# A change to a kernel

A Trainium2 kernel in raw Bass. Each change is traced through the code before it is run; then its result is given, and at the end why.

## The inputs

From the reference program:

~~~python
D_MODEL = 1024
BATCH = 1
SEQ = 512
DEPTH = 1
PLE_DIM = 256
RMS_EPS = 1e-6
RWKV_HEADS = 8
RWKV_HEAD_DIM = 64
RWKV_WIDTH = RWKV_HEADS * RWKV_HEAD_DIM
DECAY_LORA = 64
AAA_LORA = 64
GATE_LORA = 128
GN_EPS = 64e-5
RWKV_COLS = 3 * RWKV_WIDTH + DECAY_LORA + AAA_LORA + GATE_LORA
DIFF_HEADS = 4
DIFF_HEAD_DIM = 64
DIFF_QK_WIDTH = DIFF_HEADS * 2 * DIFF_HEAD_DIM
DIFF_V_DIM = 2 * DIFF_HEAD_DIM
DIFF_V_WIDTH = DIFF_HEADS * DIFF_V_DIM
DIFF_COLS = 2 * DIFF_QK_WIDTH + DIFF_V_WIDTH
ROPE_THETA = 10000.0
Q_BLOCK = 128
GATE_COLS = 2 * D_MODEL
IN_COLS = RWKV_COLS + DIFF_COLS + GATE_COLS
N_GROUPS = 4
EXPERTS_PER_GROUP = 8
N_EXPERTS = N_GROUPS * EXPERTS_PER_GROUP
TOP_K = 2
EXPERT_FF = 512
ROW_BLOCK = 128
DEPTH_2 = 2
GRID_W = 64
CTX_LEN = 256
EPS = 1e-6
N_MOD = 6
A_HEADS = 8
A_KV_HEADS = 2
A_GROUP = A_HEADS // A_KV_HEADS
A_HEAD_DIM = 64
A_WIDTH = A_HEADS * A_HEAD_DIM
A_KV_WIDTH = A_KV_HEADS * A_HEAD_DIM
A_SCALE = A_HEAD_DIM ** -0.5
B_GROUPS = 4
def setup_inputs(seed=0):
    out = dict(first_inputs(seed))
    for name, value in second_inputs(seed + 1).items():
        if name != "x":
            out[name + "_2"] = value
    return out
def setup_inputs(seed=0):
    import zlib
    import numpy as np
    out = dict(_drawn_inputs(seed))
    spreads = {}
    factors = {'rwkv_ln_b': 4.137,
     'lambda_k1': 2.88,
     'lambda_q2': 3.226,
     'lambda_k2': 4.467,
     'b_group': 3.788,
     'b_expert_router': 3.394,
     'norm_ple': 2.911,
     'norm_mix_g_2': 2.849,
     'a_q_gain_2': 8.0,
     'a_k_gain_2': 8.0,
     'pool_scale_2': 3.295,
     'na_rel_bias_2': 5.908,
     'moe_b_group_2': 36.584,
     'moe_b_expert_2': 28.186}
    for name, (base, spread) in spreads.items():
        noise = np.random.default_rng([zlib.crc32(name.encode()), seed]).standard_normal(out[name].shape)
        drawn = base * np.exp(spread * noise) if base else spread * noise
        out[name] = jnp.asarray(drawn.astype(out[name].dtype))
    for name, factor in factors.items():
        out[name] = (out[name] * factor).astype(out[name].dtype)
    return out
~~~

## The kernel

This version passes the check below. Parts that the changes do not touch are left out, as marked.

~~~python
import math
from contextlib import ExitStack
import numpy as np
import concourse.bass as bass
from concourse import mybir
ALU = mybir.AluOpType
ACT = mybir.ActivationFunctionType
AX = mybir.AxisListType
F32 = mybir.dt.float32
F32R = mybir.dt.float32r
I32 = mybir.dt.int32
U32 = mybir.dt.uint32
P = 128
D = 1024
KD = D // P
SEQ = 512
CTXL = 256
XT0 = CTXL // P
NT = SEQ // P
NTA = NT + XT0
# ... lines 21 to 28 left out
NE = 32
FF = 512
KF = FF // P
NG = 4
# ... lines 33 to 35 left out
HALF = P // 2
TOKS = 4
FIRST = {(NT, False): (17, 2), (NTA, True): (14, 4), (NT, True): (15, 3)}
# ... lines 39 to 59 left out
T_END = T_KEYP + 1
# ... lines 61 to 73 left out
        for step in range(NE):
# ... lines 75 to 80 left out
        for step in range(len(self.fixed), NE):
# ... lines 82 to 116 left out
    halves = 2 * (p % HALF) + p // HALF
# ... lines 118 to 151 left out
class Scope:
    used = []
# ... lines 154 to 166 left out
    def sb(self, name, shape, dt=F32):
        return self.stack.enter_context(self.nc.sbuf_tensor(f"{self.name}_{name}", shape, dt, side=self.side))
# ... lines 169 to 172 left out
    def sem(self, name):
        self.sems.append(self.nc.alloc_semaphore(f"{self.name}_{name}"))
        return self.sems[-1]
# ... lines 176 to 179 left out
        self.eng, self.sem, self.n = eng, sem, 0
# ... lines 181 to 193 left out
def bc_row(ap, n):
    return ap.rearrange("(a n) -> a n", a=1).to_broadcast([P, n])
def norm_phase(nc, name, xs, tab, gain, hT=None, htok=None, mods=None, ahead=None, columns=None, mix=None, out=None):
    n = len(xs)
    with Scope(nc, name) as s:
        kinds = []
# ... lines 200 to 206 left out
        which = [[k for k, m in enumerate(kinds) if m is mods[t]][0] for t in range(n)]
# ... lines 208 to 213 left out
        H = htok if htok is not None else s.sb("h", [P, n, D])
        sq = s.sb("sq", [P, D])
        ss = s.sb("ss", [P, 3, n])
        pt = [s.ps(f"pt{i}", 2) for i in range(2)]
        ssq_done, ms_done, root_done, h_done = (s.sem(k) for k in ("ssq", "ms", "root", "h"))
        t_done, evac_a, evac_v, v_own = (s.sem(k) for k in ("t", "eva", "evv", "vown"))
# ... lines 220 to 336 left out
        self.raw = [s.sb(f"{name}first{i}", [P, 1, 512]) for i in range(count)]
        self.raw_in = [s.sem(f"{name}first{i}") for i in range(count)]
# ... lines 339 to 351 left out
    index = {j: i for i, j in enumerate(jobs)}
# ... lines 353 to 363 left out
        first = ahead.raw if ahead else []
        raw = first + [s.sb(f"raw{i}", [P, 1, 512]) for i in range(RAW - len(first))]
        w = [s.pair(f"w{i}", [P, 1, 512]) for i in range(RING)]
        banks = [s.ps(f"acc{i}") for i in range(BANKS)]
        raw_in = (ahead.raw_in if ahead else []) + [s.sem(f"raw{i}") for i in range(RAW - len(first))]
        hi_done, lo_done, mm_done, own, pre_in = (s.sem(k) for k in ("hi", "lo", "mm", "own", "pre"))
# ... lines 370 to 447 left out
def linear(lhs, nk, tiles, W, cols, evac, on="v", behind=None):
    return dict(lhs=lhs, nk=nk, tiles=tiles, W=W, cols=cols, evac=evac, on=on, behind=behind)
def transpose_phase(nc, name, src, nt, nk, dst, tab, ahead=None):
    G = min(nk, 4)
# ... lines 452 to 454 left out
        t_done, hi_done, lo_done = s.sem("t"), s.sem("hi"), s.sem("lo")
# ... lines 456 to 484 left out
def heads_phase(nc, name, tab, items, T, pool=None, clear=None):
    with Scope(nc, name) as s:
# ... lines 487 to 495 left out
        loaded, sq_done, summed, ss_done, root_done, y_done, t_done, evac, evac_lo = (
            s.sem(k) for k in ("ld", "sq", "sum", "ss", "root", "y", "t", "evac", "evlo"))
        pair = isinstance(items[0]["dst"](items[0]["tiles"][0]), tuple)
        own = s.sem("own")
# ... lines 500 to 519 left out
        def _(v):
# ... lines 521 to 525 left out
                link(v.tensor_scalar(gains[i][:, :], gains[i][:, :], it["scale"], None, ALU.mult))
# ... lines 527 to 554 left out
            for j, (i, t) in enumerate(jobs):
# ... lines 556 to 563 left out
                root = st2[:, j, 0:h].rearrange("p (h e) -> p h e", e=2).unsqueeze(3).to_broadcast(full)
# ... lines 565 to 611 left out
def difference_phase(nc, name, tab, qT, kT, value, nlam, o, clear):
    jobs = [(h, t) for h in range(4) for t in range(NT)]
    nj = len(jobs)
    with Scope(nc, name) as s:
# ... lines 616 to 622 left out
        sm = s.sb("sum", [P, nj, 2])
        rs = s.sb("rsum", [P, nj, 2])
        share = s.sb("share", [P, nj])
        s_done, max_done, exp_done, mix_done, t_done, ev, pv_done, post_done, own = (
# ... lines 627 to 669 left out
        def _(act):
            for j in range(nj + 3):
                if j >= 3:
# ... lines 673 to 675 left out
                    act.activation(o[:, t, h * P:(h + 1) * P], psO[i % 2][:, 0:P], ACT.Copy,
                                   scale=rs[:, i, 0:1]).then_inc(post_done, 1)
# ... lines 678 to 714 left out
def attend_phase(nc, name, tab, slots, nk, start, prob, row, bias=None):
# ... lines 716 to 724 left out
    with Scope(nc, name) as s:
        psS = s.ps("score", 4)
        ring = [s.ps(f"turned{i}") for i in range(3)]
# ... lines 728 to 731 left out
        bs, on = row
        s_done = [s.sem(f"s{e}") for e in E]
        t_done, ev_done = ([s.sem(f"{k}{i}") for i in range(3)] for k in ("t", "ev"))
        max_done, exp_done, pv_done, rs_done, w_done, b_done, b_out, norm_done, oh_done, ol_done, own = (
# ... lines 736 to 789 left out
        def _(pe):
            def scores(p):
# ... lines 792 to 794 left out
                for n, (lo, width, key) in enumerate(sl["parts"]):
                    for z, (qz, kz) in enumerate(((0, 0), (0, 1), (1, 0))):
                        for e in E:
                            k = key(e)[kz]
                            to = psS[:, 1024 * e + lo:1024 * e + lo + width]
# ... lines 800 to 851 left out
        def _(act):
# ... lines 853 to 857 left out
            def exps(p, e):
# ... lines 859 to 865 left out
                act.activation(prob[2 * (p % 2) + e][:, 0:sl["n"]], psS[:, 1024 * e + start:1024 * e + start + sl["n"]], ACT.Exp,
                               scale=-1.0 if bias else 1.0, bias=nm[:, i:i + 1], accum_out=sm[:, i:i + 1]).then_inc(exp_done, 1)
# ... lines 868 to 905 left out
                v.tensor_tensor_reduce(near, near, sl["add"](inner[u % 2][e], edge[e]), 1.0, cm[:, i:i + 1], ALU.add, ALU.min,
                                       nm[:, i:i + 1]).then_inc(max_done, 1)
# ... lines 908 to 930 left out
def feature_phase(nc, name, hT, W, jobs, RAW=2, shift=None):
    RING, BANKS = 2, 4
    LATE = 2 if isinstance(jobs[0][3], tuple) else 1
    PARTS = 4
# ... lines 935 to 937 left out
    with Scope(nc, name) as s:
        raw = [s.sb(f"raw{i}", [P, KD, 256]) for i in range(RAW)]
        w = [s.pair(f"w{i}", [P, KD, 256]) for i in range(RING)]
        banks = [s.ps(f"acc{i}") for i in range(BANKS)]
        raw_in = [[s.sem(f"w{i}{j}") for j in range(PARTS)] for i in range(RAW)]
        hi_done, lo_done, mm_done, ev, ev_hi = (s.sem(k) for k in ("hi", "lo", "mm", "ev", "evh"))
        pair = isinstance(jobs[0][3], tuple)
# ... lines 945 to 1019 left out
                            v.tensor_scalar(keep[:, :], shift["rows"], -1.0, 1.0, ALU.mult, ALU.add).then_inc(kept, 1)
# ... lines 1021 to 1058 left out
def rwkv_prepare(nc, tab, rt, clear, pr, KR, BT, KDT, Vt, KDt, Bt, PC, bonus, gate):
# ... lines 1060 to 1063 left out
    with Scope(nc, "rr") as s:
# ... lines 1065 to 1071 left out
        low_done, lora_mm, lora_ev, sq_done, ss_mm, root_done, inv_done, wide_done, rn_done = (
# ... lines 1073 to 1075 left out
        t_done, t_ev, g_mm, g_ev, pc_done, v_own = (s.sem(k) for k in ("td", "te", "gm", "ge", "pc", "vo"))
# ... lines 1077 to 1079 left out
        def _(act):
# ... lines 1081 to 1091 left out
            def move(n):
# ... lines 1093 to 1095 left out
                act.activation(dst[:, :, i * P:(i + 1) * P], psT[n % 2][:, :].rearrange("p (t d) -> p t d", t=NT), ACT.Copy,
                               scale=(-1.0 if kind == "b" else 1.0)).then_inc(t_ev, 1)
# ... lines 1098 to 1225 left out
def rwkv_chunks(nc, tab, rtab, KR, BT, KDT, U):
    HALF = [slice(CH * q, CH * q + CH) for q in range(2)]
# ... lines 1228 to 1255 left out
    with Scope(nc, "ri") as s:
        G, BU, NB = 2, 8, 4
# ... lines 1258 to 1263 left out
        lt_done, m1, y_done, m2, x_done = ([s.sem(f"{k}{i}") for i in range(G)] for k in ("lt", "m1", "y", "m2", "x"))
# ... lines 1265 to 1269 left out
        def _(pool):
            for b, l in steps:
# ... lines 1272 to 1276 left out
                pool.tensor_tensor(LT[g][:, :, :], U[:, BU * b:BU * b + BU, 0, :], mask, ALU.mult).then_inc(lt_done[g], 1)
        @block.tensor
        def _(pe):
# ... lines 1280 to 1289 left out
            def first(b, l):
                g, n, _ = at(b, l)
                pe.wait_ge(lt_done[g], n + 1)
                pe.wait_ge(y_done[g], n)
                pe.wait_ge(x_done[g], n)
                for j in range(BU):
                    for r in HALF:
                        mm = pe.matmul(p1[g][r, j * CH:(j + 1) * CH], LT[g][r, j, :], X[g][r, 0, j, :], start=True, stop=True)
                mm.then_inc(m1[g], 1)
# ... lines 1299 to 1329 left out
        def _(v):
            eye = rtab[:, R_EYE:R_EYE + CH].unsqueeze(1).to_broadcast([P, BU, CH])
            for b, l in steps:
# ... lines 1333 to 1335 left out
                if l == 0:
                    v.wait_ge(lt_done[g], n + 1)
# ... lines 1338 to 1347 left out
def rwkv_scan(nc, tab, A, U, KR, Vt, KDt, Bt, PC, y, bonus, gate, GL, AG):
    HALF = [slice(CH * q, CH * q + CH) for q in range(2)]
    with Scope(nc, "rs") as s:
# ... lines 1351 to 1356 left out
        st_done, r_mm, r_ev, u_mm, u_ev, ys_mm, y_mm, y_ev, s_mm, own = (
            s.sem(k) for k in ("st", "rm", "re", "um", "ue", "ysm", "ym", "ye", "sm", "own"))
# ... lines 1359 to 1362 left out
        def _(sp):
            sp.dma_start(lw[:, :], bc_row(A["rwkv_ln_w"], RW)).then_inc(ld, 16)
            sp.dma_start(lb[:, :], bc_row(A["rwkv_ln_b"], RW)).then_inc(ld, 16)
# ... lines 1366 to 1461 left out
def rwkv_finish(nc, A, y, GL, AG, gate, nlam, lam_init):
    with Scope(nc, "rf") as s:
# ... lines 1464 to 1466 left out
        ld, dd, ee, cd, sd, ss, root, own = (s.sem(k) for k in ("ld", "dd", "ee", "cd", "sd", "ss", "root", "own"))
        block = s.block()
        @block.sync
        def _(sp):
            for i, n in enumerate(("lambda_q1", "lambda_k1", "lambda_q2", "lambda_k2")):
                sp.dma_start(r[:, i, :], bc_row(A[n], HD)).then_inc(ld, 16)
        @block.scalar
        def _(act):
# ... lines 1475 to 1477 left out
            act.wait_ge(ss, 1)
            act.activation(st[:, 2, :], st[:, 1, :], ACT.Sqrt).then_inc(root, 1)
# ... lines 1480 to 1482 left out
        def _(v):
            link = Chain(v, own)
# ... lines 1485 to 1488 left out
            for t, e in enumerate(every):
                v.tensor_reduce(st[:, 0, e], heads(y, t), AX.X, ALU.add).then_inc(own, 1)
            link.n += NT
            v.wait_ge(own, link.n)
# ... lines 1493 to 1495 left out
            for t, e in enumerate(every):
                v.wait_ge(sd, t + 1)
                v.tensor_reduce(st[:, 1, e], heads(sq, t), AX.X, ALU.add).then_inc(own, 1)
            link.n += NT
            v.wait_ge(own, link.n)
            v.tensor_scalar(st[:, 1, :], st[:, 1, :], 1.0 / HD, GN_EPS, ALU.mult, ALU.add).then_inc(ss, 1)
# ... lines 1502 to 1505 left out
            v.wait_ge(root, 1)
# ... lines 1507 to 1514 left out
def route_phase(nc, name, tab, xs, gain, mods, wg, bg, we, be, hbuf, stream, R, plan):
    n = len(xs)
    NL = 8 + NE
    with Scope(nc, name) as s:
        kinds = []
        for m in mods or [(gain, None)]:
            if not any(m is k for k in kinds):
                kinds.append(m)
# ... lines 1523 to 1535 stand in the diff
        gi, ei = s.sb("gi", [P, n, 8], U32), s.sb("ei", [P, n, 8], U32)
        gf = s.sb("gf", [P, n])
        pen = s.sb("pen", [P, n, NG])
        emk = s.sb("emk", [P, n, NG, EPG])
        ef = s.sb("ef", [P, 2, n])
        W = plan.n_pass
# ... lines 1542 to 1553 left out
        shift = s.sb("shift", [P, 1])
# ... lines 1555 to 1557 left out
        ge = s.sb("ge", [P, n, NG])
        gs, e2 = s.sb("gs", [P, n]), s.sb("e2", [P, n])
        big = s.sb("big", [P, NE, n])
        nb, inc_, dlt = (s.sb(k, [P, NE]) for k in ("nb", "inc", "dlt"))
        sf = s.sb("sf", [P, 2, n])
        of = s.sb("of", [P, MAXOV])
        pt = [s.ps(f"pt{i}", 2) for i in range(2)]
        psL = [s.ps(f"L{i}") for i in range(2)]
        LT = [s.sb(f"LT{i}", [P, P]) for i in range(2)]
        fold = s.sb("fold", [P, NL])
# ... lines 1568 to 1575 stand in the diff
        order_done, turn_mm, tid_done, src_done = (s.sem(k) for k in ("order", "turn", "tid", "src"))
        plan_tab, plan_in = s.sb("plan", [P, T_END]), s.sem("plan")
        ident = tab[:, C_IDENT:C_IDENT + P]
        io = tab[:, C_IO:C_IO + NE]
        block = s.block()
        @block.sync
# ... lines 1582 to 1605 stand in the diff
            for i in range(2):
                stream.gather(pool, i, hbuf, n, R)
        @block.tensor
        def _(pe):
            def logits(t):
                pe.wait_ge(evac, 2 * t + 2)
                if t >= 2:
                    pe.wait_ge(l_read, t - 1)
                for k in range(KD):
                    at_row = 64 * (k % 2)
                    mm = pe.matmul(psL[t % 2][at_row:at_row + NL, 0:P], wr[:, k, :], hT[t % 2][:, k, :], start=(k < 2),
                                   stop=(k >= KD - 2), skip_group_check=True)
                mm.then_inc(lt_done, 1)
            def by_token(t):
                if t == 0:
                    pe.wait_ge(fold_done, 1)
                pe.wait_ge(lt_out, 2 * t + 2)
                pe.matmul(psL[t % 2][:, P:P + NL], LT[t % 2][0:64 + NL, :], fold[0:64 + NL, :], start=True, stop=True
                          ).then_inc(lg, 1)
            for t in range(n):
# ... lines 1626 to 1638 stand in the diff
                    by_token(t - 2)
            logits(n - 1)
            by_token(n - 2)
            by_token(n - 1)
            pe.wait_ge(oh_done, 1)
            pe.matmul(psC[:, 0:(n + 1) * NE], tab[:, C_ONES:C_ONES + P], run[:, :, :], start=True, stop=False)
            pe.matmul(psC[:, 0:n * NE], tab[:, C_TRI:C_TRI + P], oh01[:, :, :], start=False, stop=True).then_inc(c_mm, 1)
# ... lines 1646 to 1658 left out
        def _(act):
            link = Chain(act, a_own)
            def square(t):
                if t:
                    act.wait_ge(ssq_done, t)
                act.activation(sq[:, :], xs[t], ACT.Square, accum_out=ss[:, 0, t:t + 1]).then_inc(ssq_done, 1)
            def turned(t):
                for half in range(2):
                    act.wait_ge(t_done, 2 * t + half + 1)
                    if t >= 2:
                        act.wait_ge(lt_done, t - 1)
                    act.activation(hT[t % 2][:, 4 * half:4 * half + 4, :],
                                   pt[t % 2][:, half * 512:(half + 1) * 512].rearrange("p (k t) -> p k t", k=4),
                                   ACT.Copy).then_inc(evac, 1)
            def small(t):
                act.wait_ge(lt_done, t + 1)
                if t == 0:
                    act.wait_ge(fold_done, 1)
                else:
                    act.wait_ge(lg, max(t - 1, 1))
                for half in range(2):
                    act.activation(LT[t % 2][64 * half:64 * half + NL, :], psL[t % 2][64 * half:64 * half + NL, 0:P], ACT.Copy
                                   ).then_inc(lt_out, 1)
            square(0)
            for t in range(n):
                act.wait_ge(ms_done, t + 1)
                act.activation(ss[:, 2, t:t + 1], ss[:, 1, t:t + 1], ACT.Sqrt).then_inc(root_done, 1)
# ... lines 1686 to 1699 left out
        def _(v):
            link = Chain(v, own)
            def mean(t):
                v.wait_ge(ssq_done, t + 1)
                v.tensor_scalar(ss[:, 1, t:t + 1], ss[:, 0, t:t + 1], 1.0 / D, EPS, ALU.mult, ALU.add).then_inc(ms_done, 1)
            def norm(t):
                i = which[t]
                v.wait_ge(root_done, t + 1)
                link(v.reciprocal(ss[:, 0, t:t + 1], ss[:, 2, t:t + 1]))
                v.wait_ge(rows_in[i], 32 if SH[i] is not None else 16)
                to = tok[t % TOKS]
# ... lines 1711 to 1721 stand in the diff
                v.tensor_tensor(L[:, t, :], psL[t % 2][:, P:P + NL], br[:, :], ALU.add).then_inc(l_read, 1)
                v.wait_ge(l_read, t + 1)
                link(v.max(gm[:, t, :], L[:, t, 0:8]))
                link(v.max_index(gi[:, t, :], gm[:, t, :], L[:, t, 0:8]))
            def choose(a, b):
                T = b - a
                link(v.tensor_copy(gf[:, a:b], gi[:, a:b, 0]))
                link(v.tensor_tensor(pen[:, a:b, :], io[:, 0:NG].unsqueeze(1).to_broadcast([P, T, NG]),
                                     gf[:, a:b].unsqueeze(2).to_broadcast([P, T, NG]), ALU.not_equal))
                link(v.tensor_scalar(pen[:, a:b, :], pen[:, a:b, :], NEG, None, ALU.mult))
                link(v.tensor_tensor(emk[:, a:b, :, :], L[:, a:b, 8:NL].rearrange("p t (g j) -> p t g j", j=EPG),
                                     pen[:, a:b, :].unsqueeze(3).to_broadcast([P, T, NG, EPG]), ALU.add))
# ... lines 1734 to 1741 left out
                for t in range(a, b):
                    ins = v.tensor_tensor(run[:, t + 1, :], run[:, t, :], oh01[:, t, :], ALU.add)
                    if t < n - 1:
                        link(ins)
                    else:
                        ins.then_inc(oh_done, 1)
            v.memset(wr[:, :, NG:8], 0.0).then_inc(padded, 1)
            v.memset(br[:, NG:8], NEG).then_inc(padded, 1)
            for z in LT:
                link(v.memset(z[:, :], 0.0))
            v.tensor_tensor(fold[:, :], tab[:, C_IDENT:C_IDENT + NL], tab[:, C_IDENT + 64:C_IDENT + 64 + NL], ALU.add
                            ).then_inc(fold_done, 1)
            link(v.memset(run[:, 0, :], 0.0))
            if plan.sorted:
                link(v.memset(turn[:, NE:NE + 1], float(NE)))
            mean(0)
            for t in range(n):
                if t + 1 < n:
                    mean(t + 1)
                norm(t)
                if t == 1:
                    v.wait_ge(wr_in, 64)
                if t >= 3:
                    group(t - 3)
            for t in range(max(n - 3, 0), n - 2):
                group(t)
            choose(0, n - 2)
            group(n - 2)
            group(n - 1)
            choose(n - 2, n)
            v.tensor_tensor(ge[:, :, :], L[:, :, 0:NG], gm[:, :, 0:1].to_broadcast([P, n, NG]), ALU.subtract).then_inc(a_in, 1)
# ... lines 1773 to 1776 left out
            spread = lambda row: row.unsqueeze(1).to_broadcast([P, 2 * n, NE])
# ... lines 1778 to 1780 left out
            v.wait_ge(plan_in, 16)
            v.wait_ge(c_mm, 2 if plan.sorted else 1)
            cnt = psC[:, n * NE:(n + 1) * NE]
            if plan.sorted:
                link(v.scalar_tensor_tensor(out=key[0:NE, :], in0=cnt[0:NE, :], scalar=float(NE), in1=plan_tab[0:NE, T_KEYS:T_KEYS + NE],
                                            op0=ALU.mult, op1=ALU.add))
                link(v.scalar_tensor_tensor(out=mine[0:NE, :], in0=psI[0:NE, 192:193], scalar=float(NE),
                                            in1=plan_tab[0:NE, T_KEYP:T_KEYP + 1], op0=ALU.mult, op1=ALU.add))
# ... lines 1789 to 1791 left out
                v.tensor_scalar(order[0:NE, 0:NE], plan_tab[0:NE, T_RANK:T_RANK + NE], place[0:NE, 0:1],
# ... lines 1793 to 1799 left out
            if plan.sorted:
# ... lines 1801 to 1807 left out
                link(v.tensor_scalar(shift[:, :], top, -1.0, float(NE), ALU.mult, ALU.add))
                link(v.scalar_tensor_tensor(out=beyond[:, :, :], in0=pos[:, :, :], scalar=float(P), in1=beyond[:, :, :],
                                            op0=ALU.is_ge, op1=ALU.mult))
                v.scalar_tensor_tensor(out=late[:, :, :, 0], in0=beyond[:, :, :], scalar=float(-P), in1=pos[:, :, :],
                                       op0=ALU.mult, op1=ALU.add).then_inc(own, 1)
                v.scalar_tensor_tensor(out=spare[:, :, :], in0=beyond[:, :, :], scalar=float(-HALF), in1=spare[:, :, :],
                                       op0=ALU.mult, op1=ALU.add).then_inc(own, 1)
                v.scalar_tensor_tensor(out=pass_[:, :, :], in0=beyond[:, :, :], scalar=shift[:, 0:1], in1=ef[:, :, :],
                                       op0=ALU.mult, op1=ALU.add).then_inc(own, 1)
                link.n += 3
                v.wait_ge(own, link.n)
# ... lines 1819 to 1832 left out
            if plan.sorted:
                v.tensor_copy(stream.perm[:, :], turn[:, 0:NE]).then_inc(own, 1)
# ... lines 1835 to 1868 left out
            v.tensor_copy(R.slots[:, :, :], sf[:, :, :]).then_inc(own, 1)
            v.tensor_scalar(R.rel[:, :, :], sf[:, :, :], float(-W * P), None, ALU.add).then_inc(own, 1)
# ... lines 1871 to 1875 left out
            v.tensor_copy(R.ovid[:, :], of[:, :]).then_inc(own, 1)
            v.tensor_copy(R.nov[:, :], inc_[:, NE - 1:NE]).then_inc(own, 1)
# ... lines 1878 to 1892 left out
class Stream:
    PER = 6
    COLS = KD * FF // 2
    def __init__(self, s, w1, w3, w2, plan, table, first, more, onward):
        self.plan, self.table, self.n_first = plan, table, first
        self.xin = [s.sb(f"xin{i}", [P, D]) for i in range(2)]
        self.x_in = [s.sem(f"xin{i}") for i in range(2)]
        self.perm = s.sb("perm", [P, NE], I32)
        self.ring, self.onward = first + more, onward
        total = 6 * NE
        self.end = {slot: max(q for q in range(total) if q % self.ring == slot) for slot in range(self.ring)}
# ... lines 1904 to 1912 stand in the diff
        parts += [w2.rearrange("e (p k) n -> e p (k n)", p=P)[:, :, i * self.COLS:(i + 1) * self.COLS] for i in range(2)]
        self.src = parts
        self.pieces = []
        for step in range(NE + 1):
            if step < NE:
                self.pieces += [(step, 0), (step, 1)]
            if step:
                self.pieces += [(step - 1, 4), (step - 1, 5)]
            if step < NE:
                self.pieces += [(step, 2), (step, 3)]
# ... lines 1923 to 1925 left out
                self.uses += [(q, 0), (q, 1)]
            if q:
                self.uses += [(q - 1, 4), (q - 1, 5)]
            if q < plan.n_pass:
                self.uses += [(q, 2), (q, 3)]
        self.index = {use: q + 1 for q, use in enumerate(self.uses)}
        self.last = {step: q for q, (step, column) in enumerate(plan.order)}
# ... lines 1933 to 1944 stand in the diff
        rows = self.plan.width[column]
        pool.indirect_dma_start(out=self.xin[q % 2][0:rows, :], out_offset=None, in_=hbuf[0:n * P, :],
                                in_offset=bass.IndirectOffsetOnAxis(ap=R.src[0:rows, column:column + 1], axis=0),
                                bounds_check=n * P - 1, oob_is_err=False).then_inc(self.x_in[q % 2], 16)
    def freed(self, place):
        step, j = self.fetched[place]
        return self.index[self.last[step], j]
    def have(self, pe, q, j):
        q = self.place[self.plan.order[q][0], j]
        pe.wait_ge(self.raw_in[q % self.ring], 16 * (q // self.ring + 1))
        return self.raw[q % self.ring]
def experts_phase(nc, name, tab, stream, n, hbuf, ybuf, R):
    hb = hbuf.rearrange("(b p) d -> b p d", p=P)
    yb = ybuf.rearrange("(b p) d -> b p d", p=P)
    yh = ybuf.rearrange("r (h d) -> (r h) d", h=2)
    ident = tab[:, C_IDENT:C_IDENT + P]
    plan = stream.plan
    N = plan.n_pass
    wide = [plan.width[column] == P for step, column in plan.order]
    UP = 3
    at_bank = [sum(2 if w else 1 for w in wide[:s]) for s in range(N)]
# ... lines 1966 to 1972 stand in the diff
        y = [s.sb(f"y{i}", [P, D]) for i in range(2)]
        pu = [s.ps(f"up{i}") for i in range(UP)]
        ph, px, py = s.ps("hT"), s.ps("xT", 2), s.ps("y", 2)
        at = [s.sb(f"at{i}", [P, P]) for i in range(2)]
        used, xt_done, x_out, sig_done, h_done, ht_done, ht_out, y_done = (
            s.sem(k) for k in ("used", "xt", "xo", "sig", "h", "ht", "hto", "yd"))
        y_out = [s.sem(f"yo{i}") for i in range(2)]
        ov_free, ov_half, ov_at, ov_used, ov_x, ov_up, ov_sig, ov_h, ov_turn, ov_ht, ov_mm, ov_y, moved = (
            s.sem(f"ov{k}") for k in ("free", "half", "at", "used", "x", "up", "sig", "h", "turn", "ht", "mm", "y", "moved"))
        ov_tile = [s.sem(f"ovtile{i}") for i in range(2)]
        ov_in = [s.sem(f"ovin{i}") for i in range(stream.PER)]
        ov_raw = [raw[slot] for slot in stream.spare]
        flag, ov_over = s.sb("flag", [P, 1]), s.sem("ovover")
# ... lines 1986 to 1995 stand in the diff
                    e = sp.value_load(stream.perm[0:1, step:step + 1], min_val=0, max_val=NE - 1)
                    src = stream.src[j][bass.ds(e, 1), :, :].rearrange("e p n -> p (e n)")
                sp.dma_start(raw[q % stream.ring][:, :], src).then_inc(stream.raw_in[q % stream.ring], 16)
            for slot in stream.row_slots:
                sp.wait_ge(used, stream.freed(stream.end[slot]))
            stream.onward.load_rows(sp)
            nov = sp.value_load(R.nov[0:1, 0:1], min_val=0, max_val=MAXOV)
            with sp.If(nov > 0):
                with sp.Fori(0, nov) as j:
                    e = sp.value_load(R.ovid[0:1, bass.ds(j, 1)], min_val=0, max_val=NE - 1)
                    sp.wait_ge(ov_free, sp.snap(16 * j + 16))
                    for t in range(n):
                        if t >= 2:
                            sp.wait_ge(ov_used, sp.snap(n * j + t - 1))
                        sp.dma_start(xin[t % 2][:, :], hb[t]).then_inc(ov_tile[t % 2], 16)
                        if t == 1:
                            for i in range(stream.PER):
                                src = stream.src[i][bass.ds(e, 1), :, :].rearrange("e p n -> p (e n)")
                                sp.dma_start(ov_raw[i][:, :], src).then_inc(ov_in[i], 16)
        @block.gpsimd
        def _(pool):
# ... lines 2017 to 2026 left out
            for q in range(N):
                if q + 2 < N:
                    pool.wait_ge(xt_done, q + 1)
                    stream.gather(pool, q + 2, hbuf, n, R)
# ... lines 2031 to 2034 left out
            for t in range(stream.onward.DEEP):
                stream.onward.gather(pool, t)
        @block.tensor
        def _(pe):
            def turn_x(q):
# ... lines 2040 to 2043 left out
                cols = xin[q % 2][0:rows, :].rearrange("t (p k) -> t k p", k=KD)
                for k in range(KD):
                    mm = pe.transpose(px[:, k * rows:(k + 1) * rows], cols[:, k, :], tab[0:rows, C_IDENT:C_IDENT + rows])
                mm.then_inc(xt_done, 1)
            def turn_h(q):
                pe.wait_ge(h_done, q + 1)
                rows = P if wide[q] else HALF
                cols = h[0:rows, :].rearrange("t (p k) -> t k p", k=KF)
# ... lines 2052 to 2054 left out
            def up(q, half, ks):
                x = xT[q % 2]
                if wide[q]:
                    for z in range(2):
# ... lines 2059 to 2064 left out
                        if k == 3:
                            mm.then_inc(used, 1)
                else:
                    w = [stream.have(pe, q, 2 * half + z) for z in range(2)]
                    out = pu[banks_of[q][0]]
                    for k in ks:
                        kk = 4 * half + k
                        for z in range(2):
# ... lines 2073 to 2075 left out
                            if k == 3:
                                mm.then_inc(used, 1)
            def down(q):
# ... lines 2079 to 2081 left out
                for j in range(2):
# ... lines 2083 to 2092 left out
                    mm.then_inc(used, 1)
            turn_x(0)
            for q in range(N + 1):
                if q < N:
                    pe.wait_ge(x_out, q + 1)
                    if free_after[q]:
                        pe.wait_ge(h_done, free_after[q])
# ... lines 2100 to 2117 left out
            with pe.If(nov > 0):
                with pe.Fori(0, nov) as j:
                    for t in range(n):
                        pe.wait_ge(ov_tile[t % 2], 8 * n * j + 16 * (t // 2 + 1))
                        pe.wait_ge(ov_at, n * j + t + 1)
                        cols = xin[t % 2][:, :].rearrange("t (p k) -> t k p", k=KD)
# ... lines 2124 to 2137 left out
                    cols = h[:, :].rearrange("t (p k) -> t k p", k=KF)
# ... lines 2139 to 2152 left out
        def _(act):
            def take_x(q):
                act.wait_ge(xt_done, q + 1)
                cols = KD * (P if wide[q] else HALF)
                act.activation(xT[q % 2][:, 0:cols], px[:, 0:cols], ACT.Copy).then_inc(x_out, 1)
            def gate(q):
                act.wait_ge(used, stream.index[q, 2])
                if q:
                    act.wait_ge(h_done, q)
# ... lines 2162 to 2172 left out
            with act.If(nov > 0):
                with act.Fori(0, nov) as j:
# ... lines 2175 to 2179 left out
                    act.activation(hT[:, :], ph[:, :], ACT.Copy).then_inc(ov_ht, 1)
# ... lines 2181 to 2188 left out
        def _(v):
            def take_h(q):
                v.wait_ge(ht_done, q + 1)
                cols = KF * (P if wide[q] else HALF)
                v.tensor_copy(hT[:, 0:cols], ph[:, 0:cols]).then_inc(ht_out, 1)
            def take_y(q):
                v.wait_ge(used, stream.index[q, 5])
                if q >= 2:
                    v.wait_ge(y_out[q % 2], 16 * (q // 2))
                cols = D if wide[q] else D // 2
                v.tensor_copy(y[q % 2][:, 0:cols], py[:, 0:cols]).then_inc(y_done, 1)
            def product(q):
                v.wait_ge(sig_done, q + 1)
                v.wait_ge(used, stream.index[q, 3])
# ... lines 2203 to 2205 left out
                v.tensor_tensor(h[0:rows, :], sg[0:rows, :], pu[banks_of[q][-1]][0:rows, :], ALU.mult).then_inc(h_done, 1)
# ... lines 2207 to 2233 left out
def moe(nc, name, tab, R, xs, gain, mods, wg, bg, we, be, w1, w3, w2, hbuf, ybuf, plan, table, onward):
    first, more = FIRST[len(xs), plan.sorted]
    with Scope(nc, name) as o:
        stream = Stream(o, w1, w3, w2, plan, table, first, more, onward)
        route_phase(nc, name + "r", tab, xs, gain, mods, wg, bg, we, be, hbuf, stream, R, plan)
        experts_phase(nc, name + "e", tab, stream, len(xs), hbuf, ybuf, R)
class Combine:
    DEEP = 3
    def __init__(self, nc, name, R, ybuf, mods, gates=None):
        self.R, self.ybuf, self.mods, self.gates = R, ybuf, mods, gates
        self.rows, self.kinds = [], []
# ... lines 2245 to 2251 left out
        many = len(self.rows) + sum(1 if sh is None else 2 for sc, sh in self.kinds)
# ... lines 2253 to 2255 left out
        self.SC, self.SH = [], []
        for sc, sh in self.kinds:
# ... lines 2258 to 2261 left out
        self.rows_in = [s.sem(f"rows{i}") for i in range(len(self.kinds))]
# ... lines 2263 to 2267 left out
        self.xs = xs
        self.first = [s.sb(f"first{i}", [P, D]) for i in range(2)]
        self.first_done, self.used = s.sem("first"), s.sem("used")
    def load_rows(self, sp):
        for i, (sc, sh) in enumerate(self.kinds):
# ... lines 2273 to 2304 left out
class Modulation:
    COLS = 2048
# ... lines 2307 to 2309 left out
    def side(self, s, groups, ring, first=False):
# ... lines 2311 to 2313 left out
        self.m, self.groups, self.ring, self.with_c = m, groups, ring, first
# ... lines 2315 to 2317 left out
        self.row = self.bias
# ... lines 2319 to 2322 left out
        self.c_in, self.b_in, self.silu, self.mm_done, self.row_done, self.one_done, self.gain_done, self.stored = (
            s.sem(f"ada{k}") for k in ("c", "b", "silu", "mm", "row", "one", "gain", "out"))
# ... lines 2325 to 2428 left out
class PoolSide:
# ... lines 2430 to 2433 left out
        self.w, self.sc = s.sb("poolw", [P, 4, P]), s.sb("poolsc", [P, 4])
# ... lines 2435 to 2467 left out
    def scalar(self, act, j):
# ... lines 2469 to 2475 left out
        if 0 <= j - 2 < len(self.units):
            g, k = self.units[j - 2]
            act.wait_ge(self.m2, j - 1)
            act.activation(self.parts[k]["dst"][0][:, g, :], self.ps2[k][:, 0:self.parts[k]["nt"] * P], ACT.Copy,
                           scale=self.sc[:, g:g + 1]).then_inc(self.hi, 1)
# ... lines 2481 to 2497 left out
def subln_phase(nc, tab, o, w, factor):
    n = NT * 4
    with Scope(nc, "sub") as s:
# ... lines 2501 to 2503 left out
        ld, ms, rt, own = (s.sem(k) for k in ("ld", "ms", "rt", "own"))
# ... lines 2505 to 2536 left out
def first_mixer(nc, tab, A, xs, dram, modulation):
    with Scope(nc, "m1", clear=True) as m:
# ... lines 2539 to 2542 left out
        hT = m.pair("hT", [P, KD, SEQ])
        norm_phase(nc, "n1", xs, tab, A["norm_mix"], hT=hT)
        win = A["w_in"]
        with Scope(nc, "m2") as f:
# ... lines 2547 to 2552 left out
            with Scope(nc, "m3") as q:
                pr = q.sb("pr", [P, 14, SEQ])
                rt = RwkvTables(q, A, rtab)
                feature_phase(nc, "rp", hT, win[:, 0:1792], [(m, 0, SEQ, pr[:, m, :], 1.0) for m in range(14)], RAW=1,
                              shift=dict(load=rt.load, came=rt.par_in, loads=96, rows=rt.par[:, 0:14], mu=rt.col))
# ... lines 2558 to 2567 left out
        with Scope(nc, "m5") as q:
# ... lines 2569 to 2581 left out
            heads_phase(nc, "h1", tab, [
                dict(src=part(0), heads=8, tiles=range(NT), gain=A["q_norm"], rope=lambda t: t, rope_src=rope, axes=1,
                     scale=0.125, dst=turned(qT)),
                dict(src=part(512), heads=8, tiles=range(NT), gain=A["k_norm"], rope=lambda t: t, rope_src=None, axes=1,
                     scale=1.0, dst=turned(kT))], SEQ, clear=clear)
# ... lines 2587 to 2610 left out
def ple(nc, tab, A, xs, modulation, mix):
    allt = lambda c: range(NT)
    with Scope(nc, "pl") as m:
        hT = m.pair("hT", [P, KD, SEQ])
# ... lines 2615 to 2643 left out
    for rows, n in ((range(XT0, NTA), NTA * P), (range(XT0), CTXL)):
# ... lines 2645 to 2657 left out
def even_mixer(nc, tab, A, xs, mod, modulation):
    is_x = lambda t: 0 if t >= XT0 else 1
    with Scope(nc, "e1", clear=True) as m:
        pj = m.sb("pj", [P, NTA, 1280])
        with Scope(nc, "e3") as r:
            hT = r.pair("hT", [P, KD, NTA * P])
# ... lines 2664 to 2673 left out
        with Scope(nc, "e2") as q:
            qT, kT = q.pair("qT", [P, 4, NTA * P]), q.pair("kT", [P, 2, NTA * P])
            with Scope(nc, "e4") as w:
# ... lines 2677 to 2684 left out
                heads_phase(nc, "he", tab, [
# ... lines 2686 to 2691 left out
                    dict(src=keys, heads=4, tiles=rc, gain=A["a_k_gain_2"], rope=None, rope_src=None,
                         scale=1.0, dst=turned(kT), **common)], NTA * P,
                    pool=lambda s: PoolSide(s, [A["band_x"], A["band_c"]], A["pool_w_2"], A["pool_scale_2"], pooled))
            attend_phase(nc, "ae", tab, even_pairs(qT, kT, lambda k, kv: pj[:, k, 640 + HD * kv:704 + HD * kv], oT), nk=(NTA, NTA),
                         start=0, prob=[q.sb(f"prob{i}", [P, NTA * P])[:, :] for i in range(4)],
                         row=[pj[:, i, 0:256] for i in range(2)])
        G = [m.sb(f"G{j}", [P, D]) for j in range(2)]
# ... lines 2699 to 2701 left out
def odd_pairs(qT, kT, vv):
    near = [(0, 1), (0, 1, 2), (1, 2, 3), (2, 3)]
    slots = []
    for m in range(8):
        for t in (0, 1, 3, 2):
            n = P * len(near[t])
            first = CTXL + P * near[t][0]
# ... lines 2709 to 2727 left out
def odd_mixer(nc, tab, A, xs, ctx, mod, relpad, mix):
    is_x = lambda t: 0 if t >= XT0 else 1
    with Scope(nc, "o2") as q:
        hT = q.pair("hT", [P, KD, NTA * P])
# ... lines 2732 to 2739 left out
        with Scope(nc, "o4") as w:
# ... lines 2741 to 2745 left out
                def rows(r):
                    base = relpad[h * 15 + 7 - r:h * 15 + 8 - r, :]
                    return bass.AP(tensor=base.tensor, offset=base.offset + HD - 17, ap=[[P - 1, 16], [16 * P, 8], [1, WIN]])
# ... lines 2749 to 2756 left out
            attend_phase(nc, "ao", tab, odd_pairs(qT, kT, vv), nk=(4, 5), start=256,
                         bias=dict(load=load, loads=8, mask=mask, parts=(5, 2), inner=384, edge=512, home=home),
                         prob=[w.sb(f"prob{i}", [P, 512])[:, :] for i in range(2)] + [ctx[:, i, 0:640] for i in range(2)],
                         row=[w.sb(k, [P, 256])[:, :] for k in ("brow", "on")])
        G = [q.sb("G0", [P, D])]
# ... lines 2762 to 2764 left out
def fused_blocks(nc, A, out, upto=None):
    Scope.used = []
    hbuf = nc.dram_tensor("hbuf", [NTA * P, D], F32, kind="Internal").ap()
# ... lines 2768 to 2770 left out
    with nc.allow_non_contiguous_dma("parameter vectors, once"), Scope(nc, "g") as g:
# ... lines 2772 to 2802 left out
        xs = [ctx[:, t, :] for t in range(XT0)] + xq
        load_phase(nc, "lc", [(ctx[:, :, :], A["ctx_2"].rearrange("(t p) d -> p t d", p=P))])
        for l in range(2):
# ... lines 2806 to 2809 left out
            pair = [(mod(j, 4), mod(j, 3)) for j in range(2)]
# ... lines 2811 to 2876 left out
~~~

## The check

Each version is built for the chip and then run in the instruction-level simulator with its race detector on. The run must end, and the outputs must be finite and agree with the reference within bounds. A version can fail by a data race, a semaphore race, a deadlock, NaN or inf, wrong values, a read of memory that it has not written, or a refusal by the build. The simulator fills memory that was never written with NaN and refuses most reads of bytes that still belong to an earlier tile.

## Change 1, to the kernel above

~~~diff
--- before.py
+++ after.py
@@ -1523,13 +1523,21 @@
         if not mods:
             mods = [kinds[0]] * n
         which = [[k for k, m in enumerate(kinds) if m is mods[t]][0] for t in range(n)]
-        SC = [s.sb(f"scale{i}", [P, D]) for i in range(len(kinds))]
-        SH = [s.sb(f"shift{i}", [P, D]) if k[1] is not None else None for i, k in enumerate(kinds)]
+        halves = [[h[:, i * D:(i + 1) * D] for i in range(2)] for h in stream.lend()]
+        tok = [h[:, :] for h in stream.xin] + halves.pop(0)
+        rows_home = [h for pair in halves for h in pair]
+        many = sum(1 if k[1] is None else 2 for k in kinds)
+        rows_home += [s.sb(f"row{i}", [P, D])[:, :] for i in range(len(rows_home), many)]
+        SC, SH = [], []
+        for k in kinds:
+            SC.append(rows_home.pop(0))
+            SH.append(rows_home.pop(0) if k[1] is not None else None)
+        own_hT = [h.rearrange("p (k t) -> p k t", t=P) for h in rows_home[:2]]
+        hT = own_hT + [s.sb(f"hT{i}", [P, KD, P])[:, :, :] for i in range(len(own_hT), 2)]
         sq = s.sb("sq", [P, D])
         ss = s.sb("ss", [P, 3, n])
-        tok = stream.xin + [s.sb(f"tok{i}", [P, D]) for i in range(2, min(n, TOKS))]
-        hT = [s.sb(f"hT{i}", [P, KD, P]) for i in range(2)]
         wr = s.sb("wr", [P, KD, NL])
+        wgc, wec = s.sb("wgc", [P, KD, NG]), s.sb("wec", [P, KD, NE])
         br = s.sb("br", [P, NL])
         L = s.sb("L", [P, n, NL])
         gm, em = s.sb("gm", [P, n, 8]), s.sb("em", [P, n, 8])
@@ -1568,8 +1576,8 @@
         psC, psI = s.ps("C"), s.ps("I")
         rows_in = [s.sem(f"rows{i}") for i in range(len(kinds))]
         stored = [s.sem(f"stored{i}") for i in range(TOKS)]
-        wr_in, padded, ssq_done, ms_done, root_done, h_done, lt_done, lt_out, fold_done = (
-            s.sem(k) for k in ("wr", "padded", "ssq", "ms", "root", "h", "lt", "lto", "fold"))
+        wr_in, wr_done, padded, ssq_done, ms_done, root_done, h_done, lt_done, lt_out, fold_done = (
+            s.sem(k) for k in ("wr", "wrd", "padded", "ssq", "ms", "root", "h", "lt", "lto", "fold"))
         t_done, evac, lg, l_read, oh_done, c_mm, at_done, i_mm = (
             s.sem(k) for k in ("t", "ev", "lg", "lr", "oh", "cm", "at", "im"))
         a_in, a_out, own, a_own = (s.sem(k) for k in ("ai", "ao", "own", "aown"))
@@ -1582,24 +1590,35 @@
         def _(sp):
             def rows(i):
                 sc, sh = kinds[i]
-                sp.dma_start(SC[i][:, :], bc_row(sc, D)).then_inc(rows_in[i], 16)
+                sp.dma_start(SC[i], bc_row(sc, D)).then_inc(rows_in[i], 16)
                 if sh is not None:
-                    sp.dma_start(SH[i][:, :], bc_row(sh, D)).then_inc(rows_in[i], 16)
+                    sp.dma_start(SH[i], bc_row(sh, D)).then_inc(rows_in[i], 16)
             rows(0)
+            sp.dma_start(wgc[:, :, :], wg.rearrange("(p k) n -> p k n", p=P)).then_inc(wr_in, 16)
+            sp.dma_start(wec[:, :, :], we.rearrange("(p k) n -> p k n", p=P)).then_inc(wr_in, 16)
+            for i in range(1, len(kinds)):
+                rows(i)
+            stream.first(sp, 0, 2)
             sp.wait_ge(padded, 2)
-            sp.dma_start(wr[:, :, 0:NG], wg.rearrange("(p k) n -> p k n", p=P)).then_inc(wr_in, 16)
-            sp.dma_start(wr[:, :, 8:NL], we.rearrange("(p k) n -> p k n", p=P)).then_inc(wr_in, 16)
             sp.dma_start(br[:, 0:NG], bc_row(bg, NG)).then_inc(wr_in, 16)
             sp.dma_start(br[:, 8:NL], bc_row(be, NE)).then_inc(wr_in, 16)
             sp.dma_start(plan_tab[:, :], stream.table).then_inc(plan_in, 16)
-            for i in range(1, len(kinds)):
-                rows(i)
-            stream.first(sp)
+            stream.first(sp, 2, stream.n_first)
+            for t in range(2, min(n, TOKS)):
+                sp.wait_ge(stored[t], 16)
+                sp.wait_ge(t_done, 2 * t + 2)
+            stream.first(sp, stream.n_first, stream.n_first + 1)
+            sp.wait_ge(h_done, n)
+            sp.wait_ge(lt_done, n)
+            stream.first(sp, stream.n_first + 1, stream.ring)
         @block.gpsimd
         def _(pool):
+            pool.wait_ge(wr_in, 32)
+            pool.tensor_copy(wr[:, :, 0:NG], wgc[:, :, :]).then_inc(wr_done, 1)
+            pool.tensor_copy(wr[:, :, 8:NL], wec[:, :, :]).then_inc(wr_done, 1)
             for t in range(n):
                 pool.wait_ge(h_done, t + 1)
-                pool.dma_start(hbuf[t * P:(t + 1) * P, :], tok[t % TOKS][:, :]).then_inc(stored[t % TOKS], 16)
+                pool.dma_start(hbuf[t * P:(t + 1) * P, :], tok[t % TOKS]).then_inc(stored[t % TOKS], 16)
             for i, z in enumerate(stored):
                 pool.wait_ge(z, 16 * ((n - 1 - i) // TOKS + 1))
             pool.wait_ge(src_done, 1)
@@ -1626,13 +1645,14 @@
                 pe.wait_ge(h_done, t + 1)
                 if t >= 2:
                     pe.wait_ge(evac, 2 * t - 2)
-                cols = tok[t % TOKS][:, :].rearrange("t (p k) -> t k p", k=KD)
+                cols = tok[t % TOKS].rearrange("t (p k) -> t k p", k=KD)
                 for k in range(KD):
                     mm = pe.transpose(pt[t % 2][:, k * P:(k + 1) * P], cols[:, k, :], ident)
                     if k % 4 == 3:
                         mm.then_inc(t_done, 1)
                 if t == 0:
-                    pe.wait_ge(wr_in, 64)
+                    pe.wait_ge(padded, 2)
+                    pe.wait_ge(wr_done, 2)
                 else:
                     logits(t - 1)
                 if t >= 2:
@@ -1711,11 +1731,10 @@
                 if t >= TOKS:
                     v.wait_ge(stored[t % TOKS], 16 * (t // TOKS))
                     v.wait_ge(t_done, 2 * (t - TOKS) + 2)
-                ins = v.scalar_tensor_tensor(out=to[:, :], in0=xs[t], scalar=ss[:, 0, t:t + 1], in1=SC[i][:, :],
-                                             op0=ALU.mult, op1=ALU.mult)
+                ins = v.scalar_tensor_tensor(out=to, in0=xs[t], scalar=ss[:, 0, t:t + 1], in1=SC[i], op0=ALU.mult, op1=ALU.mult)
                 if SH[i] is not None:
                     link(ins)
-                    ins = v.tensor_tensor(to[:, :], to[:, :], SH[i][:, :], ALU.add)
+                    ins = v.tensor_tensor(to, to, SH[i], ALU.add)
                 ins.then_inc(h_done, 1)
             def group(t):
                 v.wait_ge(lg, t + 1)
@@ -1904,9 +1923,9 @@
         by_end = sorted(range(first), key=lambda slot: self.end[slot])
         lent = onward.row_tiles + onward.y_tiles
         self.row_slots, self.lent = by_end[:len(onward.row_tiles)], by_end[:len(lent)]
-        own = iter([s.sb(f"raw{i}", [P, self.COLS]) for i in range(first - len(lent))])
-        self.raw = [lent[self.lent.index(slot)] if slot in self.lent else next(own) for slot in range(first)]
-        self.raw_in = [s.sem(f"raw{i}") for i in range(first)]
+        own = iter([s.sb(f"raw{i}", [P, self.COLS]) for i in range(self.ring - len(lent))])
+        self.raw = [lent[self.lent.index(slot)] if slot in self.lent else next(own) for slot in range(self.ring)]
+        self.raw_in = [s.sem(f"raw{i}") for i in range(self.ring)]
         self.spare = [slot for slot in range(first) if slot not in self.lent][:self.PER]
         parts = [w.rearrange("e (p k) n -> e p (k n)", p=P)[:, :, i * self.COLS:(i + 1) * self.COLS]
                  for i in range(2) for w in (w1, w3)]
@@ -1933,12 +1952,11 @@
         known = [p for p in self.pieces if p[0] < len(plan.fixed)]
         self.fetched = known + [p for p in self.pieces if p[0] >= len(plan.fixed)]
         self.place = {piece: q for q, piece in enumerate(self.fetched)}
-    def grow(self, s):
-        more = range(self.n_first, self.ring)
-        self.raw += [s.sb(f"raw{i}", [P, self.COLS]) for i in more]
-        self.raw_in += [s.sem(f"raw{i}") for i in more]
-    def first(self, sp):
-        for q, (step, j) in enumerate(self.fetched[:self.n_first]):
+    def lend(self):
+        return [self.raw[slot] for slot in range(self.n_first, self.ring)]
+    def first(self, sp, a, b):
+        for q in range(a, b):
+            step, j = self.fetched[q]
             sp.dma_start(self.raw[q][:, :], self.src[j][self.plan.fixed[step]]).then_inc(self.raw_in[q], 16)
     def gather(self, pool, q, hbuf, n, R):
         step, column = self.plan.order[q]
@@ -1966,7 +1984,6 @@
     banks_of = [[(at_bank[s] + i) % UP for i in range(2 if wide[s] else 1)] for s in range(N)]
     free_after = [max([r for r in range(s) if set(banks_of[r]) & set(banks_of[s])], default=-1) + 1 for s in range(N)]
     with Scope(nc, name) as s:
-        stream.grow(s)
         raw, xin, x_in = stream.raw, stream.xin, stream.x_in
         xT = [s.sb(f"xT{i}", [P, D]) for i in range(2)]
         hT, sg, h = s.sb("hT", [P, FF]), s.sb("sig", [P, FF]), s.sb("h", [P, FF])
@@ -1986,10 +2003,9 @@
         block = s.block()
         @block.sync
         def _(sp):
-            for q in range(stream.n_first, len(stream.fetched)):
+            for q in range(stream.ring, len(stream.fetched)):
                 step, j = stream.fetched[q]
-                if q >= stream.ring:
-                    sp.wait_ge(used, stream.freed(q - stream.ring))
+                sp.wait_ge(used, stream.freed(q - stream.ring))
                 if step < len(plan.fixed):
                     src = stream.src[j][plan.fixed[step]]
                 else:
~~~

### Trace

1. The diff, hunk by hunk.
 - Route allocations: `SC`, `SH`, `tok[2:4]` and `hT` move into halves of the slots that `stream.lend()` returns. `wgc` and `wec` are new.
 - Semaphores: `wr_done` is new.
 - Sync queue: the router weights go to `wgc`/`wec` on `wr_in`. The `rows(i)` loads and slots 0 and 1 come early, the biases follow `padded`, and the lent slots are filled after waits.
 - Pool: waits `wr_in` for 32 and copies twice into `wr`.
 - PE: the first logits wait on `padded` and `wr_done` instead of `wr_in` 64.
 - Vector: `to`, `SC[i]` and `SH[i]` are now plain APs.
 - Stream: all `ring` slots are allocated at construction. `grow` is gone, and `first` takes a range.
 - Experts: the fetch loop starts at `ring`.

2. Shapes. `COLS` = 8*512/2 = 2048, so a slot yields two [128, 1024] halves.
 - NTA sorted (14, 4): slots 14 to 17 are lent. Slot 14 gives `tok[2]` and `tok[3]`, and six halves remain. With two scale/shift kinds, four hold rows and two hold `hT`.
 - NT sorted (15, 3), with one such kind: four halves remain, two for rows and two for `hT`.
 - NT unsorted (17, 2), with one gain: two halves remain, one for `SC[0]` and one for `hT[0]`, and `hT1` is allocated.
 The rearrange with t=128 gives [128, 8, 128], as before. Names and shapes agree.

3. Space. For NTA the old route held 16 KiB of rows, 8 KiB of extra `tok` and 8 KiB of `hT`, 32 KiB in all. Four lent slots are 32 KiB. NT sorted is 24 against 24 and unsorted is 20 against 20. The growth is `wgc` 8*4*4 = 128 bytes plus `wec` 8*32*4 = 1024 bytes. The total cannot be formed from the printed lines. In experts the ring has the size `grow` used to give it.

4. Do the prefetched pieces all have a fixed expert? `first` indexes `plan.fixed[step]` up to q = 17 or 18.
 - Sorted: the old code already fetched 14 or 15 fixed pieces, which needs at least three fixed steps. Three steps put 18 pieces at the head of `fetched`, exactly enough for q = 17.
 - Unsorted: q = 18 needs a fourth fixed step. `stream.perm` is written only under `if plan.sorted`, so an unsorted plan has no other source for its expert numbers. The lines filling `fixed` are left out, but nothing printed points to a fault.

5. Can slot `n_first` be overwritten while `tok[2]` or `tok[3]` is live? For n = 6, tokens 4 and 5 go to `tok[0]` and `tok[1]`, so each lent tile is used once. Sync waits `stored[2]` and `stored[3]` at 16, which is the whole increment of each one's single store. It then waits `t_done` 6 and 8, the second halves of transposes 2 and 3. The vector write precedes both through `h_done`. Both readers are covered, for n = 4 as well.

6. Can the remaining slots be overwritten while rows or `hT` are live? Sync waits `h_done` n, whose last increment comes from the last reader of `SC` or `SH`. It also waits `lt_done` n, incremented once per `logits`, whose last matmul follows all reads of `hT`. ScalarE's writes to `hT` precede those matmuls through `evac`. The overwrite is ordered.

7. Can the queues lock up? Sync's late waits need `stored[3]`, hence Pool, hence `wr_in` and `h_done`. Every `wr_in` DMA is issued before those late waits, behind only `padded`, which two vector memsets raise before any vector wait. PE needs `wr_done` 2, which comes after those DMAs. No cycle appears.

8. Now the bytes of `wr`. Pool copies `wgc` [128,8,4] into `wr[:, :, 0:NG]` and `wec` [128,8,32] into `wr[:, :, 8:NL]`. The vector memset covers columns 4 to 7. The writers are disjoint, all operands are SBUF, and PE waits on both `padded` 2 and `wr_done` 2. The consumer of `wr` is ordered after its writers, provided the copies read landed data.

9. Does Pool's wait prove that? `pool.wait_ge(wr_in, 32)` stands before the copies. Four DMAs raise `wr_in`: `wgc`, `wec`, `br[:, 0:NG]` and `br[:, 8:NL]`, each by 16. The intended meaning of 32 is the first two. Between `wec` and the bias DMAs, sync issues `rows(i)` and `stream.first(sp, 0, 2)` and then executes `sp.wait_ge(padded, 2)`. None of these waits for `wr_in`. `padded` comes from `v.memset(wr[:, :, NG:8], 0.0)` and `v.memset(br[:, NG:8], NEG)`, which depend on neither weight load. All four DMAs can therefore be in flight together.

10. Does the shared queue rescue it? The Trainium skill's page on DMA says completion is not FIFO per issuing engine, and that two in-flight DMAs on one semaphore can let a wait pass before the earlier one has landed. Example: `wgc` has contributed 8, `wec` 8 and the two biases 16 in total. The value is 32 while half the engines of each weight load are still writing. Different increments meet the same wait, and the copy of `wec` is then not ordered after its load.

11. Was this exposed before? The old waits on `wr_in` were both for 64, the full sum, which no mixture can reach early. Vector's `v.wait_ge(wr_in, 64)` keeps that form. The route phase's other loads of rows, slots and gathered tiles have one semaphore per slot or kind (`rows_in[i]`, `raw_in[...]`, `x_in[q % 2]`). The 32 is the only new partial count over several outstanding DMAs, and no later line closes it.

12. The remaining place, experts: q starts at `ring` and always waits `used` for `freed(q - ring)`. Slots below `ring` were loaded once, each on its own `raw_in` at 16, and `have` waits 16*(q//ring+1). This agrees.

13. Weighing. The reuse of lent slots is ordered, and shapes and operands fit. The fault is Pool's wait for 32 on `wr_in`, which the bias loads can help to meet. It lies at the start of the first route phase and follows from issue structure, not from rare timing. It should be reported as a semaphore race. The unordered read of `wgc`/`wec` is the same fault seen as data. The residual doubt is whether the detector treats DMAs of one queue as ordered.

Verdict before the run: it fails with a semaphore race (chance of passing: 13 in 100).

### Result

The version failed with a semaphore race.

~~~text
SemaphoreRace: Pool (I-6803) waits for semaphore $142 f1r_wr >= 32, which can be met by SP (I-6769) (incremented it to 16), SP (I-6770) (incremented it to 32) and also by SP (I-6774) (incremented it to 48), SP (I-6775) (incremented it to 64): on hardware the wait may pass after either.
~~~

## Trying a fix

Step 9 found it: Pool (I-6803) waits $142 f1r_wr for 32, meant for `wgc` and `wec` (I-6769, I-6770, to 16 and 32). The bias loads I-6774 and I-6775 (to 48 and 64) must be issued only after those two have landed.

~~~diff
--- before.py
+++ after.py
@@ -1601,4 +1601,5 @@
             stream.first(sp, 0, 2)
             sp.wait_ge(padded, 2)
+            sp.wait_ge(wr_in, 32)
             sp.dma_start(br[:, 0:NG], bc_row(bg, NG)).then_inc(wr_in, 16)
             sp.dma_start(br[:, 8:NL], bc_row(be, NE)).then_inc(wr_in, 16)
~~~

When sync passes `wr_in` 32, only the two weight loads have raised it, so both bias increments are ordered after the increments Pool counts. Vector's 64 stays the full sum. The added wait needs only DMAs issued earlier on sync, so it closes no cycle, and it takes no semaphore or space. The remaining risk is a fault in the lent slots that this race hid. Chance of passing: 86 in 100.

The patched version passed the check.

The pass confirms that the biases, once held until both weight loads have landed, no longer race with Pool's wait; the patched version was not run on a chip. The patch cures the fault but adds more order than needed: `plan_tab` and the loads of `stream.first(sp, 2, stream.n_first)` and after now also wait for the weights. Putting the biases on a semaphore of their own, with Vector waiting for their full 32, would keep that overlap.

## Why change 1 failed

For a wait for at least a count, an increment that it did not count is safe when it is ordered after the wait, or after the increments that the wait counted. Here `padded` gave neither order. Before the change PE and Vector both waited for 64, the full sum of the same four loads.

A chip could be harmed: the Trainium skill's DMA page says completion is not FIFO per issuing engine, and reports stale data on trn2 when in-flight DMAs share a semaphore. This kernel's own chip behaviour is not run.

The trace in hindsight. The forecast before the change's run was right. Steps 9 and 10 decided it, and the example 8 + 8 + 16 = 32 recounts correctly. Step 11 names what had protected the semaphore, the waits for 64.

The result settles the doubt left in step 13: the checker does not take the increments of one queue's DMAs as ordered.

Step 4 leans on left-out lines for the unsorted plan's fourth fixed step. Step 3 could form no space total. The patched version was built and passed, so neither the expert numbers nor the space was at fault.

To carry over. When a change adds a wait for part of a DMA semaphore's total, list every DMA that raises it and check that each one that the wait does not count is issued only after that wait is met, or only after the loads that it counts have landed. Either order is enough. A wait that was safe at the full sum does not make a partial count on the same semaphore safe.
